# A change to a kernel

A Trainium2 kernel in raw Bass for eight cores. Each change is traced through the code before it is run; then its result is given, and at the end why.

## The inputs

From the reference program:

~~~python
D_MODEL = 1024
BATCH = 1
SEQ = 1024
DEPTH = 2
DEC_BATCH = 8
DEC_SEQ = 4
PAST_LEN = 512
PAGE_SIZE = 128
N_A_LAYERS = DEPTH // 2
N_B_LAYERS = DEPTH - N_A_LAYERS
SSM_GROUP = 16
SSM_GROUPS = D_MODEL // SSM_GROUP
SSM_STATE = 64
DT_MIN = 0.001
DT_MAX = 0.1
N_HEADS = 8
HEAD_DIM = D_MODEL // (2 * N_HEADS)
V_DIM = 2 * HEAD_DIM
Q_DIM = N_HEADS * 2 * HEAD_DIM
KV_DIM = Q_DIM + N_HEADS * V_DIM
D_FF = 4 * D_MODEL
NUM_BUCKETS = 32
MAX_DISTANCE = 128
Q_BLOCK = 128
N_MOD = 6
ALPHA = (2.0 * DEPTH) ** 0.25
BETA = (8.0 * DEPTH) ** -0.25
LN_EPS = 1e-5
NEG_INF = -1e30
kernel_name = "yoco_s5_diffattn_decoder_step"
~~~

The reference program's inputs, by name, type and shape, before any split over the cores:

~~~text
x_prompt: float32 [1, 1024, 1024]
x_sample: float32 [8, 4, 1024]
state_ssm_re: float32 [1, 8, 64, 64]
state_ssm_im: float32 [1, 8, 64, 64]
cache_k: float32 [40, 128, 8, 2, 64]
cache_v: float32 [40, 128, 8, 128]
page_table: int32 [8, 4]
c_prompt: float32 [1, 1024]
c_sample: float32 [8, 1024]
rel_bias: float32 [32, 8]
w_ada: float32 [2, 1024, 6144]
b_ada: float32 [2, 6144]
ln_g: float32 [2, 2, 1024]
ln_b: float32 [2, 2, 1024]
ssm_lam_re: float32 [1, 64, 64]
ssm_lam_im: float32 [1, 64, 64]
ssm_log_dt: float32 [1, 64]
ssm_b_re: float32 [1, 64, 64, 16]
ssm_b_im: float32 [1, 64, 64, 16]
ssm_c_re: float32 [1, 64, 16, 64]
ssm_c_im: float32 [1, 64, 16, 64]
ssm_d: float32 [1, 1024]
ssm_w_glu_a: float32 [1, 1024, 1024]
ssm_w_glu_b: float32 [1, 1024, 1024]
w_ada_kv: float32 [1024, 2048]
b_ada_kv: float32 [2048]
w_kv: float32 [1024, 2048]
attn_w_q: float32 [1, 1024, 1024]
attn_lam: float32 [1, 4, 64]
attn_subln_g: float32 [1, 128]
attn_w_o: float32 [1, 1024, 1024]
mlp_w1: float32 [2, 1024, 4096]
mlp_w2: float32 [2, 4096, 1024]
~~~

## The kernel

This version passes the check below. Parts that the changes do not touch are left out, as marked.

~~~python
import math
from contextlib import ExitStack, contextmanager
import numpy as np
# ... lines 4 to 10 stand in the diff
P = 128
D = 1024
KT = D // P
SEQ = 1024
NCORES = 8
NB, ST = 1, 4
NS = 8
NT = SEQ + NS
OWN = SEQ // NCORES
OT = OWN + NS
NCH = 3
CH = NT // NCH
LASTP = SEQ - 2 * CH
NC2 = 1 + NB
G, GC, NP = 64, 16, 64
GB = P // GC
L = 8
NCK = SEQ // L
H, HD, VD = 8, 64, 128
DFF = 4096
PAGE = 128
# ... lines 32 to 37 stand in the diff
NEG = -1e30
LAM_INIT = 0.8 - 0.6 * math.exp(-0.3)
NMOD = 14
WC = 256
# ... lines 42 to 48 left out
NPT = EIS + 1
class Chain:
    def __init__(self, eng, sem):
        self.eng, self.sem, self.n, self.base = eng, sem, 0, 0
# ... lines 53 to 56 left out
    def turn(self, i, per_turn, before=0):
# ... lines 58 to 92 left out
def params_block(nc, a, m):
    MAG = 12582912.0
    with ExitStack() as c:
        sb = lambda n, s, d=F32: c.enter_context(nc.sbuf_tensor(n, s, d, side="right"))
# ... lines 97 to 101 left out
        rows = sb("prows", [G, NPT, P])
# ... lines 103 to 112 left out
        signal = c.enter_context(semaphores(nc))
        S = lambda n: signal(n)
# ... lines 115 to 136 left out
        for half, (x, y) in enumerate((("ssm_c_re", "ssm_c_im"), ("ssm_c_im", "ssm_c_re"))):
# ... lines 138 to 141 left out
        for half, (x, y) in enumerate((("state_ssm_re", "state_ssm_im"), ("state_ssm_im", "state_ssm_re"))):
# ... lines 143 to 407 left out
    layer, first = divmod(2 * D + n * WC, 6 * D)
    w = a["w_ada"][layer] if layer < 2 else a["w_ada_kv"]
    return w.rearrange("(k p) n -> p k n", p=P)[:, :, first:first + WC]
def ssm_block(nc, a, m):
    with ExitStack() as c:
        sb = lambda n, s, d=F32: c.enter_context(nc.sbuf_tensor(n, s, d, side="right"))
        signal = c.enter_context(semaphores(nc))
        S = lambda n: signal(n)
# ... lines 416 to 424 left out
        low, tz = sb("low", [2 * GC + NC2, GB * (2 * L - 1) * GC]), sb("tz", [P, GB, P])
# ... lines 426 to 432 left out
        before = sb("before", [P, GB, NCK + 1])
# ... lines 434 to 436 left out
        x_in, xs_in, tz_in = S("s_x_in"), S("s_xs_in"), S("s_tz_in")
# ... lines 438 to 450 stand in the diff
        def turns(engine, turn):
# ... lines 452 to 454 left out
        def _(sp):
# ... lines 456 to 493 left out
        def _(pool):
# ... lines 495 to 516 left out
        def _(act):
# ... lines 518 to 529 left out
            def turn(i, s, last):
# ... lines 531 to 545 left out
                act.activation(gys.rearrange("b t (g h) -> b g t h", h=GC),
                               m.ps[0:NB, 2, :].rearrange("b (g t h) -> b g t h", h=GC, t=ST),
# ... lines 548 to 557 stand in the diff
                act.wait_ge(arow_out[n], 16 * (ADA_SLOTS // 4))
        @blk.tensor
        def _(pe):
            pe.sem_inc(g_turned, 1)
# ... lines 562 to 572 left out
            def turn(i, s, last):
# ... lines 574 to 589 left out
                pe.wait_ge(u_out, i + 1)
                for g in range(GB):
                    q = pe.matmul(m.ps[0:GC, 2 + g // 4, (g % 4) * P:(g % 4 + 1) * P], bcur[:, g, :], v1[:, g, 0:L, :],
# ... lines 593 to 599 stand in the diff
                pe.wait_ge(kb_ready, i + 1)
# ... lines 601 to 618 left out
                pe.wait_ge(xs_out, i + 2)
                for t in range(L):
                    pe.transpose(bank(0, t), gy[:, t, :], m.ident[:])
                for t in range(ST):
# ... lines 623 to 629 stand in the diff
            q.then_inc(st_done, 1)
        @blk.vector
        def _(v):
# ... lines 633 to 639 stand in the diff
                v1, h0cur, h0xcur = v1s[:, s], h0s[:, s], h0xs[:, s]
                gsl = bass.ds(i * GB, GB)
# ... lines 642 to 655 left out
            def turn(i, s, last):
# ... lines 657 to 666 left out
                halves = slice(0, NP), slice(NP, P)
# ... lines 668 to 689 left out
                tt(ss[:, :, gsl].rearrange("p b g -> p g b"), t1,
                   m.ps[:, 6, 0:GB * NB].rearrange("p (g b) -> p g b", b=NB), ALU.add).then_inc(xs_out, 1)
# ... lines 692 to 705 stand in the diff
            assert ch.n == PER - first, ch.n
            v.wait_ge(st_done, 1)
            v.tensor_copy(sout[0], m.ps[0:G, 0, 0:P]).then_inc(st_copied, 1)
            v.wait_ge(st_done, 2)
# ... lines 710 to 749 stand in the diff
    w = LASTP if n == NCH - 1 else CH
    gp, gs = (m.modt[:, tile + gate * KT, b:b + 1] for b in range(NC2))
    xt = m.x[:, tile, :]
    if n == NCH - 1:
        ch(v.tensor_tensor(tmp, src[:, w:CH], gs.to_broadcast([P, NS]), ALU.mult))
        ch(v.tensor_tensor(xt[:, SEQ:NT], xt[:, SEQ:NT], tmp, ALU.add))
# ... lines 756 to 770 stand in the diff
        pe.wait_ge(summed, count)
        if i >= 1:
            pe.wait_ge(self.centred, i)
        pe.matmul(m.ps[:, 6, 0:CH], m.ones[:], m.xsum[:, chunk(i)], start=True, stop=True).then_inc(self.mean_done, 1)
    def centre(self, v, m, i):
        v.wait_ge(self.mean_done, i + 1)
        mean = m.ps[:, 6, 0:CH].rearrange("p (o t) -> p o t", o=1).to_broadcast([P, KT, CH])
        v.tensor_tensor(m.x[:, :, chunk(i)], m.x[:, :, chunk(i)], mean, ALU.subtract).then_inc(self.centred, 1)
    def square(self, act, m, i):
        act.wait_ge(self.centred, i + 1)
        act.activation(self.work(m, i), m.x[:, :, chunk(i)], ACT.Square).then_inc(self.squared, 1)
    def variance(self, pe, m, i):
# ... lines 783 to 785 left out
        work = self.work(m, i)
# ... lines 787 to 789 left out
    def deviation(self, act, m, i):
        act.wait_ge(self.var_done, i + 1)
        act.activation(m.xsum[:, chunk(i)], m.ps[:, 7, 0:CH], ACT.Sqrt, bias=m.eps[:]).then_inc(self.std_ready, 1)
    def scale(self, v, ch, m, i):
        v.wait_ge(self.std_ready, i + 1)
        ch(v.reciprocal(m.xsum[:, chunk(i)], m.xsum[:, chunk(i)]))
        rstd = m.xsum[:, chunk(i)].rearrange("p (o t) -> p o t", o=1).to_broadcast([P, KT, CH])
        v.tensor_tensor(m.x[:, :, chunk(i)], m.x[:, :, chunk(i)], rstd, ALU.mult).then_inc(self.scaled, 1)
# ... lines 798 to 830 stand in the diff
    bat = m.bat[:, 2 * KT:NMOD * KT].rearrange("p (t o) -> p t o", o=1).to_broadcast([P, LATE, NC2])
# ... lines 832 to 837 left out
    tt, ts = v.tensor_tensor, v.tensor_scalar
# ... lines 839 to 850 left out
def modulate(v, ch, m, dst, n, tiles=slice(0, KT)):
    parts = ((0, slice(0, OWN)), (1, slice(OWN, TW)))
    wide = lambda x, b, w: x[:, n, tiles, b:b + 1].to_broadcast([P, tiles.stop - tiles.start, w])
    for b, cols in parts:
        q = v.tensor_tensor(dst[:, tiles, cols], m.xo[:, tiles, cols], wide(m.cs, b, cols.stop - cols.start), ALU.mult)
    ch(q)
    for b, cols in parts:
        q = v.tensor_tensor(dst[:, tiles, cols], dst[:, tiles, cols], wide(m.cb, b, cols.stop - cols.start), ALU.add)
    return q
def first_layer_block(nc, a, m, st):
    with ExitStack() as c:
        signal = c.enter_context(semaphores(nc))
# ... lines 863 to 876 stand in the diff
        xrows = m.kt[:].rearrange("p h t -> p (h t)")[:, 0:SEQ // P * D].rearrange("p (t f) -> p t f", f=D)
        tiles = [(m.xsum[0:ST, 0:D], a["x_sample"].rearrange("b t f -> (b t) f"), SEQ, ST)]
# ... lines 879 to 881 left out
        row_bank = lambda t: 2 + 2 * (t % 3) if t < BEFORE else 6
# ... lines 883 to 890 stand in the diff
        ups = [[(f, n) for f in range(HK) for n in range(NCH)] for _ in range(TURNS)]
        ups[0] = [(f, n) for n in range(NCH) for f in range(HK)]
        downs = [[(t, n) for t in range(KT) for n in range(NCH)] for _ in range(TURNS)]
# ... lines 894 to 910 stand in the diff
        cols = lambda w: w.rearrange("(k p) n -> p k n", p=P)
        w1, w2, wk, wq = cols(a["mlp_w1"][0]), cols(a["mlp_w2"][0]), cols(a["w_kv"]), cols(a["attn_w_q"][0])
        def pieces(n):
            if n < W1:
                return glu_halves(a, st, n)
            if n < KV0:
                e, j = divmod(n - W1, 4)
                if j < 2:
                    parts, src = KT, w1[:, :, e * HK * P + j * WC:e * HK * P + (j + 1) * WC]
                else:
                    parts, src = HK, w2[:, e * HK:(e + 1) * HK, (j - 2) * 512:(j - 1) * 512]
            else:
# ... lines 923 to 929 stand in the diff
            for t, (dst, src, _, _) in enumerate(tiles):
                sp.dma_start(dst, src).then_inc(row_in[t], 16)
                if t == 3:
# ... lines 933 to 956 stand in the diff
            sp.dma_start(a["o_v_sample"].rearrange("b t h e -> (b t) (h e)"), m.v[row:row + ST, TT - 1, :]).then_inc(m.stored, 16)
            sp.dma_start(a["o_v_prompt"][0].rearrange("p h e -> p (h e)"), m.v[:, TT - 2, :]).then_inc(m.stored, 16)
            sp.wait_ge(values_in, 16)
            sp.wait_ge(m.stored, 64 + 32 + 32)
        @blk.gpsimd
        def _(pool):
            def add_up(order, g, x_in, count, summed):
# ... lines 964 to 967 left out
                else:
                    pool.wait_ge(summed, order.index((t - 1, n)) + 1)
                    pool.tensor_tensor(m.xsum[:, chunk(n)], m.xsum[:, chunk(n)], m.x[:, t, chunk(n)], ALU.add).then_inc(summed, 1)
            def add_glu(first, last):
                for p in range(first, last):
                    add_up(pairs, p, x_done, p + 1, glu_sums)
# ... lines 974 to 1014 stand in the diff
                act.wait_ge(pair_done, p + 1)
                if p >= 2:
                    act.wait_ge(pair_out, p - 1)
                act.activation(sig[:, p % 2], m.ps[:, 2 * (p % 3) + 1, 0:CH], ACT.Sigmoid).then_inc(sig_ready, 1)
            def squares(e, first, last):
# ... lines 1020 to 1083 stand in the diff
            def gate(p):
                t, n = pairs[p]
                v.wait_ge(sig_ready, p + 1)
                v.tensor_tensor(prod[:, p % 2], m.ps[:, 2 * (p % 3), 0:CH], sig[:, p % 2], ALU.mult).then_inc(pair_out, 1)
                v.wait_ge(pair_out, p + 1)
                gated_add(v, ch, m, prod[:, p % 2], 2, t, n, x_done, tmp[:])
# ... lines 1090 to 1098 stand in the diff
                    t, n = downs[e][g]
                    v.wait_ge(down_done, e * DOWN + g + 1)
                    gated_add(v, ch, m, m.ps[:, g % 6, 0:CH], 5, t, n, bank_free, tmp[:])
            def keep(first, last):
                for g in range(first, last):
                    n, what, t, ck = groups[g]
# ... lines 1105 to 1113 left out
                    elif what == "v":
                        if s == 0 and t == TT - 1:
                            v.wait_ge(m.stored, 64 + 32)
                        q = v.tensor_copy(m.v[:, t, s * WC:(s + 1) * WC], m.ps[:, g % 6, 0:WC])
                    else:
# ... lines 1119 to 1125 stand in the diff
            v.sem_inc(mods_read, 1)
            for n in range(NCH):
                v.wait_ge(rows_copied, tiles_for[n])
                if n == NCH - 1:
                    v.wait_ge(pads, 1)
# ... lines 1131 to 1152 stand in the diff
            v.wait_ge(gained, 1)
            add(0, 0, DOWN)
# ... lines 1155 to 1159 left out
            norm1.centre(v, m, 0)
            add(LAST, 10, 14)
# ... lines 1162 to 1176 stand in the diff
            ch(v.tensor_tensor(m.xo[:], m.xo[:], coef(32), ALU.add))
            modulate(v, ch, m, m.oh, 3).then_inc(modulated, 1)
# ... lines 1179 to 1196 stand in the diff
                for j in range(2):
                    glu_half(p, j)
            def bank(e, g):
                if e * TURN + g >= 6:
                    pe.wait_ge(bank_free, e * TURN + g - 5)
                else:
                    pe.wait_ge(pair_out, len(pairs) - 2 + g // 2)
                return m.ps[:, g % 6, 0:CH]
# ... lines 1205 to 1230 stand in the diff
                    q = pe.transpose(m.ps[0:n, 6 + h // 4, (h % 4) * P:(h % 4 + 1) * P], m.kt[:, h, first:first + n], m.ident[:])
                q.then_inc(turned, 1)
            def project(first, last):
                for g in range(first, last):
                    n, what, t, ck = groups[g]
                    if g == first_q:
                        pe.wait_ge(kv_free, end[KS - 1])
                        turn_keys(P, SEQ - P)
# ... lines 1239 to 1250 stand in the diff
                        pe.wait_ge(kv_free, g - 5)
                    else:
                        pe.wait_ge(bank_free, TURNS * TURN + g - 5)
# ... lines 1254 to 1265 stand in the diff
            def turn_row(t):
                src, _, _, n = tiles[t]
# ... lines 1268 to 1284 left out
            for t in range(BEFORE, len(tiles)):
                turn_row(t)
# ... lines 1287 to 1301 stand in the diff
            norm0.variance(pe, m, 2)
            up(0, 4, UP)
# ... lines 1304 to 1322 left out
def backwards(x):
    step, n = x.ap[-1]
    return bass.AP(x.tensor, x.offset + (n - 1) * step, [*x.ap[:-1], [-step, n]])
def attention_block(nc, a, m):
    with ExitStack() as c:
        sb = lambda n, s, d=F32: c.enter_context(nc.sbuf_tensor("t_" + n, s, d, side="right"))
        signal = c.enter_context(semaphores(nc))
        S = lambda n: signal("t_" + n)
        KB = SEQ // P
        HS = H * ST
        R, RH = P, P // H
# ... lines 1334 to 1361 left out
        ck = a["cache_k"].rearrange("n p h c d -> (n p) (h c d)")
# ... lines 1363 to 1601 left out
def layer_block(nc, a, m):
    with ExitStack() as c:
        sb = lambda n, s, d=F32: c.enter_context(nc.sbuf_tensor("e_" + n, s, d, side="right"))
        signal = c.enter_context(semaphores(nc))
        S = lambda n: signal("e_" + n)
        raw = sb("raw", [P, RING, KT * WC])
        FT = DFF // P
        TPS = WC // P
        hid, relu = sb("hid", [P, FT, TW]), sb("relu", [P, 2, TPS, TW])
        work, sums, std, gain = sb("work", [P, KT, TW]), sb("sums", [P, KT, TW]), sb("std", [P, 2, TW]), sb("gain", [P, 1])
        rows, srows = sb("rows", [P, D]), sb("srows", [ST, D])
        landed = [S(f"landed{i}") for i in range(RING)]
        used, squared, summed, deviated, ready = S("used"), S("squared"), S("summed"), S("deviated"), S("ready")
        added, relu_ready, hid_ready, y_ready, chain = S("added"), S("relu"), S("hid"), S("y"), S("dve")
        half_done, turned, copied, heads_set, inverse, spread = (
            S("half_done"), S("turned"), S("copied"), S("heads_set"), S("inverse"), S("spread"))
# ... lines 1618 to 1786 left out
def program(nc, a):
    with ExitStack() as c:
        sb = lambda n, s, d=F32: c.enter_context(nc.sbuf_tensor(n, s, d))
        m = Mem()
        m.stored = c.enter_context(nc.semaphore("outputs_stored"))
        m.ps = c.enter_context(nc.psum_tensor("ps", [P, 8, 512], F32))
# ... lines 1793 to 1798 left out
        with ExitStack() as held, ExitStack() as keys:
            with ExitStack() as ch:
                with ExitStack() as c1:
# ... lines 1802 to 1809 left out
                    m.spread = sb1("spread", [P, 2, G])
# ... lines 1811 to 1817 stand in the diff
                m.xo, m.oh = sbh(held, "xo", [P, KT, OT]), sbh(held, "oh", [P, KT, OT])
                m.pair = sbh(held, "pair", [P, 4, CH])
                m.q = m.pair[:].rearrange("p n t -> p (n t)")[:, 0:H * OT].rearrange("p (h t) -> p h t", t=OT)
                xv = sbh(keys, "xv", [P, (KT + 1) * NT])
# ... lines 1822 to 1828 stand in the diff
                first_layer_block(nc, a, m, st)
# ... lines 1830 to 1853 left out
    own.update(c_valid=valid, c_keymask=keymask)
    return {name + "_in": np.ascontiguousarray(x) for name, x in own.items()}
def kernel(**inputs):
# ... lines 1857 to 1873 left out
    for name, _ in _OUTS:
        parts = [x["out_" + name] for x in r]
# ... lines 1876 to 1880 left out
~~~

## The check

Each version is built for the chip and then run in the instruction-level simulator with its race detector on. The run must end, and the outputs must be finite and agree with the reference within bounds. A version can fail by a data race, a semaphore race, a deadlock, NaN or inf, wrong values, a read of memory that it has not written, or a refusal by the build. The simulator fills memory that was never written with NaN and refuses most reads of bytes that still belong to an earlier tile.

## Change 1, to the kernel above

~~~diff
--- before.py
+++ after.py
@@ -4,7 +4,6 @@
 import concourse.bass as bass
 from concourse import mybir
 F32 = mybir.dt.float32
-F32R = mybir.dt.float32r
 I32 = mybir.dt.int32
 ALU = mybir.AluOpType
 ACT = mybir.ActivationFunctionType
@@ -32,6 +31,7 @@
 PAST = 512
 NPG = PAST // PAGE
 RING = 12
+SLOTS1 = 8
 TW = OWN + ST
 ALPHA = (2.0 * 2) ** 0.25
 LN_EPS = 1e-5
@@ -438,13 +438,13 @@
         y_done = S("s_y_done")
         u_turned, w_turned, k_done, xx_done, g_turned, st_done = (
             S("s_u_turned"), S("s_w_turned"), S("s_k_done"), S("s_xx_done"), S("s_g_turned"), S("s_st_done"))
-        u_out, w_out, gelu_out, g_hi = S("s_u_out"), S("s_w_out"), S("s_gelu"), S("s_g_hi")
-        gen, kb_ready, pq_ready, xs_out, g_lo, st_copied = (S("s_gen"), S("s_kb"), S("s_pq"), S("s_xs_out"), S("s_g_lo"), S("s_st_cp"))
+        u_out, w_out, gelu_out, h_out = S("s_u_out"), S("s_w_out"), S("s_gelu"), S("s_h_out")
+        gen, kb_ready, pq_ready, xs_out, st_copied = (S("s_gen"), S("s_kb"), S("s_pq"), S("s_xs_out"), S("s_st_cp"))
         rot_ready, rot_used, zero_ready = S("s_rot"), S("s_rot_used"), S("s_zero")
         dve_chain, pool_chain = S("s_dve"), S("s_pool")
         zeros = [(u[:, :, NCK:NU], 0.0), (kb, 0.0), (before[:, :, 0:1], 0.0),
                  (es[:, :, 0:1], 0.0), (ec[:, :, 0:1], 1.0),
-                 (m.hhi[:, :, SEQ + ST:NT].bitcast(F32), 0.0), (m.hlo[:, :, SEQ + ST:NT].bitcast(F32), 0.0)]
+                 (m.h[:, :, SEQ + ST:NT], 0.0)]
         blk = c.enter_context(nc.Block())
         UNITS = ADA_PER // 2
         row_bank = lambda unit: 3 if unit % UNITS == 1 else 7
@@ -548,10 +548,10 @@
                                ACT.Gelu_apprx_tanh).then_inc(gelu_out, 1)
                 keep_row(units[2])
                 act.wait_ge(g_turned, i + 2)
-                act.copy(m.hhi[:, bass.ds(i, 1), 0:SEQ].rearrange("p o (c t) -> p (o t) c", t=L),
+                act.copy(m.h[:, bass.ds(i, 1), 0:SEQ].rearrange("p o (c t) -> p (o t) c", t=L),
                          m.ps[:, 0:2, :].rearrange("p u (t c) -> p (u t) c", c=NCK))
-                act.copy(m.hhi[:, bass.ds(i, 1), SEQ:SEQ + ST].rearrange("p o (b t) -> p (o t) b", t=ST),
-                         m.ps[:, 6, 0:ST].rearrange("p (t b) -> p t b", b=NB)).then_inc(g_hi, 1)
+                act.copy(m.h[:, bass.ds(i, 1), SEQ:SEQ + ST].rearrange("p o (b t) -> p (o t) b", t=ST),
+                         m.ps[:, 6, 0:ST].rearrange("p (t b) -> p t b", b=NB)).then_inc(h_out, 1)
             regroup(0)
             turns(act, turn)
             for n in range(2):
@@ -593,7 +593,8 @@
                                   start=True, stop=True)
                 q.then_inc(k_done, 1)
                 pe.wait_ge(w_out, i + 1)
-                pe.wait_ge(g_lo, i + 1)
+                if i >= 1:
+                    pe.wait_ge(h_out, i)
                 for g in range(GB):
                     pe.matmul(bank(0, g), w[:, g, :], u[:, g, 0:NCK], start=True, stop=True)
                 pe.wait_ge(xs_out, i + 1)
@@ -623,7 +624,7 @@
                     q = pe.transpose(m.ps[:, 6, t * NB:(t + 1) * NB], gys[:, t, :], m.ident[0:NB, 0:NB])
                 q.then_inc(g_turned, 1)
             turns(pe, turn)
-            pe.wait_ge(g_lo, KT + 1)
+            pe.wait_ge(h_out, KT)
             pe.transpose(m.ps[0:G, 0, 0:P], last_state[:], m.ident[:]).then_inc(st_done, 1)
             for b in range(NB):
                 q = pe.transpose(m.ps[0:G, 1 + b // 4, (b % 4) * P:(b % 4 + 1) * P], ss[:, b, :], m.ident[:])
@@ -633,7 +634,6 @@
             ch = Chain(v, dve_chain)
             tt = v.tensor_tensor
             v.sem_inc(rot_used, 1)
-            v.sem_inc(g_lo, 1)
             v.sem_inc(xs_out, 1)
             v.wait_ge(zero_ready, len(zeros))
             def generate(i, s):
@@ -692,14 +692,6 @@
                 v.wait_ge(xs_out, i + 2)
                 if not last:
                     generate(i + 1, 1 - s)
-                v.wait_ge(g_hi, i + 1)
-                for dst, src in (
-                    (lambda x: x[:, bass.ds(i, 1), 0:SEQ].rearrange("p o (c t) -> p (o t) c", t=L),
-                     m.ps[:, 0:2, :].rearrange("p u (t c) -> p (u t) c", c=NCK)),
-                    (lambda x: x[:, bass.ds(i, 1), SEQ:SEQ + ST].rearrange("p o (b t) -> p (o t) b", t=ST),
-                     m.ps[:, 6, 0:ST].rearrange("p (t b) -> p t b", b=NB))):
-                    q = tt(dst(m.hlo), src, dst(m.hhi).bitcast(F32), ALU.subtract)
-                q.then_inc(g_lo, 1)
             generate(0, 0)
             first, PER = ch.n, 12
             turns(v, turn)
@@ -710,40 +702,20 @@
             v.tensor_copy(sout[1], m.ps[0:G, 1, 0:P]).then_inc(st_copied, 1)
 class Stream:
     def __init__(self, nc, c, name):
-        sb = lambda n, d=F32: c.enter_context(nc.sbuf_tensor(f"{name}_{n}", [P, 2, KT * WC], d))
-        self.raw, self.hi, self.lo = sb("wraw"), sb("whi", F32R), sb("wlo", F32R)
+        self.raw = c.enter_context(nc.sbuf_tensor(f"{name}_wraw", [P, SLOTS1, KT * WC], F32))
         signal = c.enter_context(semaphores(nc))
-        self.landed = [signal(f"{name}_landed0"), signal(f"{name}_landed1")]
-        self.hi_ready, self.lo_ready = signal(f"{name}_hi_ready"), signal(f"{name}_lo_ready")
+        self.landed = [signal(f"{name}_landed{n}") for n in range(SLOTS1)]
     def load(self, sp, n, pieces, free=None, count=None):
-        if n >= 2:
-            sp.wait_ge(free or self.lo_ready, count or n - 1)
+        if n >= SLOTS1:
+            sp.wait_ge(free, count)
         for dst, src in pieces:
-            sp.dma_start(dst, src).then_inc(self.landed[n % 2], 16)
+            sp.dma_start(dst, src).then_inc(self.landed[n % SLOTS1], 16)
     def landed_by(self, n):
-        glu = min(n, KT - 2 + n % 2)
-        return 32 * (glu // 2 + 1) + 16 * (n // 2 - glu // 2)
-    def cut_hi(self, act, n, done=None, count=None, slot=None):
-        slot = n if slot is None else slot
-        act.wait_ge(self.landed[slot % 2], self.landed_by(slot))
-        if done is not None:
-            act.wait_ge(done, count)
-        act.copy(self.hi[:, n % 2], self.raw[:, slot % 2]).then_inc(self.hi_ready, 1)
-    def cut_lo(self, pool, n, slot=None):
-        slot = n if slot is None else slot
-        pool.wait_ge(self.hi_ready, n + 1)
-        pool.tensor_tensor(self.lo[:, n % 2], self.raw[:, slot % 2], self.hi[:, n % 2].bitcast(F32),
-                           ALU.subtract).then_inc(self.lo_ready, 1)
-    def wait_landed(self, pe, slot):
-        pe.wait_ge(self.landed[slot % 2], self.landed_by(slot))
-    def wait_cut(self, pe, n):
-        pe.wait_ge(self.lo_ready, n + 1)
+        return sum(32 if i < KT else 16 for i in range(n % SLOTS1, n + 1, SLOTS1))
+    def wait_landed(self, pe, n):
+        pe.wait_ge(self.landed[n % SLOTS1], self.landed_by(n))
     def parts(self, n, k):
-        return tuple(x[:, n % 2].rearrange("p (k n) -> p k n", k=k) for x in (self.hi, self.lo))
-def three_pass(pe, out, lhs, rhs, first, last):
-    pe.matmul(out, lhs[0], rhs[0], start=first, stop=False)
-    pe.matmul(out, lhs[1], rhs[0], start=False, stop=False)
-    return pe.matmul(out, lhs[0], rhs[1], start=False, stop=last)
+        return self.raw[:, n % SLOTS1].rearrange("p (k n) -> p k n", k=k)
 def chunk(n):
     return slice(n * CH, (n + 1) * CH)
 def gated_add(v, ch, m, src, gate, tile, n, free, tmp):
@@ -756,15 +728,15 @@
     v.scalar_tensor_tensor(xt[:, n * CH:n * CH + w], src[:, 0:w], gp, xt[:, n * CH:n * CH + w],
                            ALU.mult, ALU.add).then_inc(free, 1)
 def glu_halves(a, st, t):
-    view = st.raw[:, t % 2].rearrange("p (h k n) -> p h k n", h=2, n=P)
+    view = st.raw[:, t % SLOTS1].rearrange("p (h k n) -> p h k n", h=2, n=P)
     return [(view[:, h], w[0].rearrange("(k p) n -> p k n", p=P)[:, :, t * P:(t + 1) * P])
             for h, w in enumerate((a["ssm_w_glu_a"], a["ssm_w_glu_b"]))]
 class Norm:
-    def __init__(self, S, name, n, pool_tiles):
-        self.n, self.pool_tiles = n, pool_tiles
+    def __init__(self, S, name, n):
+        self.n = n
         (self.mean_done, self.centred, self.squared, self.var_done, self.std_ready, self.scaled, self.samples_ready,
-         self.h_ready, self.hi_ready, self.pool_low, self.dve_low) = (S(f"{name}_{step}") for step in (
-             "mean", "centred", "squared", "var", "std", "scaled", "samples", "h", "hi", "pool_low", "dve_low"))
+         self.h_ready) = (S(f"{name}_{step}") for step in (
+             "mean", "centred", "squared", "var", "std", "scaled", "samples", "h"))
     def work(self, m, i):
         return m.kt[:, :, chunk(i)]
     def mean(self, pe, m, i, summed, count):
@@ -798,33 +770,20 @@
         if i == NCH - 1:
             v.wait_ge(self.scaled, NCH)
             coef = lambda x: x[:, self.n, :, 1:NC2].to_broadcast([P, KT, NS])
-            dst = self.work(m, i)[:, :, LASTP:CH]
+            dst = m.h[:, :, SEQ:NT]
             ch(v.tensor_tensor(dst, m.x[:, :, SEQ:NT], coef(m.cs), ALU.mult))
             v.tensor_tensor(dst, dst, coef(m.cb), ALU.add).then_inc(self.samples_ready, 1)
     def modulate(self, act, m, i):
         act.wait_ge(self.scaled, i + 1)
         width = LASTP if i == NCH - 1 else CH
-        work = self.work(m, i)
         for k in range(KT):
-            q = act.activation(work[:, k, 0:width], m.x[:, k, i * CH:i * CH + width], ACT.Identity,
+            q = act.activation(m.h[:, k, i * CH:i * CH + width], m.x[:, k, i * CH:i * CH + width], ACT.Identity,
                                scale=m.cs[:, self.n, k, 0:1], bias=m.cb[:, self.n, k, 0:1])
         q.then_inc(self.h_ready, 1)
-        act.wait_ge(self.h_ready, i + 1)
+    def wait_input(self, pe, i):
+        pe.wait_ge(self.h_ready, i + 1)
         if i == NCH - 1:
-            act.wait_ge(self.samples_ready, 1)
-        act.copy(m.hhi[:, :, chunk(i)], work).then_inc(self.hi_ready, 1)
-    def low(self, engine, m, i, tiles, done):
-        engine.wait_ge(self.hi_ready, i + 1)
-        engine.tensor_tensor(m.hlo[:, tiles, chunk(i)], self.work(m, i)[:, tiles], m.hhi[:, tiles, chunk(i)].bitcast(F32),
-                             ALU.subtract).then_inc(done, 1)
-    def low_pool(self, pool, m, i):
-        self.low(pool, m, i, slice(0, self.pool_tiles), self.pool_low)
-    def low_dve(self, v, m, i):
-        self.low(v, m, i, slice(self.pool_tiles, KT), self.dve_low)
-    def wait_input(self, pe, i):
-        if self.pool_tiles:
-            pe.wait_ge(self.pool_low, i + 1)
-        pe.wait_ge(self.dve_low, i + 1)
+            pe.wait_ge(self.samples_ready, 1)
 def modulations(v, ch, m):
     tt, ts = v.tensor_tensor, v.tensor_scalar
     LATE = (NMOD - 2) * KT
@@ -863,14 +822,14 @@
         S = lambda n: signal("f_" + n)
         tmp = c.enter_context(nc.sbuf_tensor("f_tmp", [P, NS], F32, side="right"))
         sig, prod = m.pair[:, 0:2], m.pair[:, 2:4]
-        relu, sq = m.pair[:, 0:2], m.pair[:, 2:4]
+        relu, RELU = m.pair, 4
         pair_done, sig_ready, pair_out, x_done, glu_sums = S("pair"), S("sig"), S("pair_out"), S("x_done"), S("glu_sums")
-        up_done, down_done, relu_ready, bank_free, hid_hi, hid_lo, mlp_sums, gained = (
-            S("up"), S("down"), S("relu"), S("free"), S("hid_hi"), S("hid_lo"), S("mlp_sums"), S("gained"))
+        up_done, down_done, relu_ready, bank_free, mlp_sums, gained = (
+            S("up"), S("down"), S("relu"), S("free"), S("mlp_sums"), S("gained"))
         done, kv_free, half_added, values_in = S("done"), S("kv_free"), S("half"), S("values_in")
         turned, copied = S("turned"), S("copied")
         modulated, chain = S("modulated"), S("dve")
-        norm0, norm1 = Norm(S, "n0", 0, 3), Norm(S, "n1", 1, 0)
+        norm0, norm1 = Norm(S, "n0", 0), Norm(S, "n1", 1)
         rows_turned, rows_copied, pads, arows_in, arows_turned, mods_read = (
             S("rows_turned"), S("rows_copied"), S("pads"), S("arows_in"), S("arows_turned"), S("mods_read"))
         LATE = (NMOD - 2) * KT
@@ -883,8 +842,9 @@
         tiles_for = [1 + -(-min(SEQ, (n + 1) * CH) // P) for n in range(NCH)]
         arows = m.tail[0:LATE, 0:NC2 * P].rearrange("r (b f) -> r b f", b=NC2)
         blk = c.enter_context(nc.Block())
-        pairs = [(t, n) for t in range(KT - 2) for n in range(NCH)]
-        pairs += [(t, n) for n in range(NCH) for t in range(KT - 2, KT)]
+        pairs = [(t, n) for t in range(KT - 4) for n in range(NCH)]
+        pairs += [(t, n) for n in range(NCH) for t in range(KT - 4, KT)]
+        ready_at = [pairs.index((KT - 1, n)) + 1 for n in range(NCH)]
         glu_end = [max(p for p, (t, _) in enumerate(pairs) if t == tile) + 1 for tile in range(KT)]
         HK, TURNS, UP, DOWN = 4, DFF // (4 * P), 4 * NCH, KT * NCH
         TURN = UP + DOWN
@@ -894,17 +854,14 @@
         downs[-1] = [(t, n) for n in range(NCH) for t in range(KT)]
         W1, LAST = KT, TURNS - 1
         KV0 = W1 + 4 * TURNS
-        khi, klo = m.kk[:, 0], m.kk[:, 1]
         up_end = lambda e, half: max(g for g, (f, _) in enumerate(ups[e]) if f // 2 == half) + 1
-        last_a = max(g for g, (t, _) in enumerate(downs[-1]) if t < KT // 2) + 1
+        down_end = lambda e, half: max(g for g, (t, _) in enumerate(downs[e]) if t // (KT // 2) == half) + 1
         TT, KS, QS, TPS = SEQ // P + 1, D // WC, D // WC, WC // P
         order = [("k", s) for s in range(KS)] + [(what, s) for s in range(KS) for what in ("q", "v")]
         SLOTS = len(order)
         place = {x: n for n, x in enumerate(order)}
-        cut_of = {n: KV0 + sum(what != "q" for what, _ in order[:n]) for n, (what, _) in enumerate(order) if what != "q"}
-        groups = [(n, "k", t, ck) for ck in range(NCH) for n in range(2) for t in range(TPS)]
-        groups += [(n, what, t, ck) for n, (what, _) in enumerate(order) if n >= 2
-                   for ck in range(NCH if what == "k" else 1) for t in range(TT if what == "v" else TPS)]
+        groups = [(n, "k", t, ck) for ck in range(NCH) for n in range(KS) for t in range(TPS)]
+        groups += [(n, what, t, 0) for n, (what, _) in enumerate(order) if n >= KS for t in range(TT if what == "v" else TPS)]
         end = [max(g for g, x in enumerate(groups) if x[0] == n) + 1 for n in range(SLOTS)]
         first_q = groups.index((place["q", 0], "q", 0, 0))
         rows = m.v[:, TT - 1, :]
@@ -923,7 +880,16 @@
                 what, s = order[n - KV0]
                 s += KS * (what == "v")
                 parts, src = KT, (wq if what == "q" else wk)[:, :, s * WC:(s + 1) * WC]
-            return [(st.raw[:, n % 2].rearrange("p (k n) -> p k n", k=parts), src)]
+            return [(st.parts(n, parts), src)]
+        def freed(n):
+            if n < W1:
+                return pair_done, glu_end[n]
+            if n < KV0:
+                e, j = divmod(n - W1, 4)
+                if j < 2:
+                    return up_done, e * UP + up_end(e, j)
+                return down_done, e * DOWN + down_end(e, j - 2)
+            return done, end[n - KV0]
         @blk.sync
         def _(sp):
             st.load(sp, 0, pieces(0))
@@ -933,24 +899,11 @@
                     for b in range(NC2):
                         sp.dma_start(arows[:, b, :], a["s_mod"][b].rearrange("(r f) -> r f", f=P)).then_inc(arows_in, 16)
                     st.load(sp, 1, pieces(1))
-            def load_projection(n):
-                before = n - 2
-                if before < 0:
-                    st.load(sp, KV0 + n, pieces(KV0 + n))
-                elif order[before][0] == "q":
-                    st.load(sp, KV0 + n, pieces(KV0 + n), done, end[before])
+            for n in range(2, KV0 + SLOTS):
+                if n < SLOTS1:
+                    st.load(sp, n, pieces(n))
                 else:
-                    st.load(sp, KV0 + n, pieces(KV0 + n), st.lo_ready, cut_of[before] + 1)
-            for n in range(2, KV0):
-                st.load(sp, n, pieces(n))
-            for n in range(place["v", 0] + 2):
-                load_projection(n)
-            sp.wait_ge(copied, 1)
-            sp.dma_start(a["o_k_prompt"][0].rearrange("p h c d -> p (h c d)"), rows).then_inc(m.stored, 16)
-            sp.wait_ge(copied, 2)
-            sp.dma_start(a["o_k_sample"].rearrange("b t h c d -> (b t) (h c d)"), m.tail[32:32 + ST]).then_inc(m.stored, 16)
-            for n in range(place["v", 0] + 2, SLOTS):
-                load_projection(n)
+                    st.load(sp, n, pieces(n), *freed(n - SLOTS1))
             sp.wait_ge(kv_free, end[SLOTS - 1])
             row = P - NS
             sp.dma_start(m.vn, m.v[row:row + ST, TT - 1, :]).then_inc(values_in, 16)
@@ -974,41 +927,9 @@
             def add_mlp(first, last):
                 for g in range(first, last):
                     add_up(downs[-1], g, bank_free, LAST * TURN + UP + g + 1, mlp_sums)
-            def hidden_low(e, first, last):
-                for g in range(first, last):
-                    f, n = ups[e][g]
-                    pool.wait_ge(hid_hi, e * UP + g + 1)
-                    pool.tensor_tensor(klo[:, f, chunk(n)], sq[:, g % 2], khi[:, f, chunk(n)].bitcast(F32),
-                                       ALU.subtract).then_inc(hid_lo, 1)
             pool.memset(m.x[:, :, SEQ + ST:NT], 0.0).then_inc(pads, 1)
-            st.cut_lo(pool, 1)
-            for t in range(KT - 2):
-                add_glu(t * NCH, (t + 1) * NCH)
-                st.cut_lo(pool, t + 2)
-            add_glu(18, 22)
-            norm0.low_pool(pool, m, 0)
-            st.cut_lo(pool, W1)
-            add_glu(22, 24)
-            st.cut_lo(pool, W1 + 1)
-            norm0.low_pool(pool, m, 1)
-            hidden_low(0, 0, 4)
-            norm0.low_pool(pool, m, 2)
-            for e in range(TURNS):
-                if e > 0:
-                    st.cut_lo(pool, W1 + 4 * e + 1)
-                half = up_end(e, 0)
-                hidden_low(e, 4 if e == 0 else 0, half)
-                st.cut_lo(pool, W1 + 4 * e + 2)
-                hidden_low(e, half, UP)
-                st.cut_lo(pool, W1 + 4 * e + 3)
-                if e < LAST:
-                    st.cut_lo(pool, W1 + 4 * e + 4)
-            add_mlp(0, last_a)
-            st.cut_lo(pool, KV0)
-            add_mlp(last_a, DOWN)
-            for n in range(1, SLOTS):
-                if n in cut_of:
-                    st.cut_lo(pool, cut_of[n], KV0 + n)
+            add_glu(0, len(pairs))
+            add_mlp(0, DOWN)
         @blk.scalar
         def _(act):
             def sigmoid(p):
@@ -1020,64 +941,48 @@
                 for g in range(first, last):
                     f, n = ups[e][g]
                     act.wait_ge(up_done, e * UP + g + 1)
-                    act.activation(relu[:, g % 2], m.ps[:, g % 6, 0:CH], ACT.Relu).then_inc(relu_ready, 1)
-                    act.wait_ge(bank_free, e * TURN + g + 1)
-                    act.copy(khi[:, f, chunk(n)], sq[:, g % 2]).then_inc(hid_hi, 1)
+                    if g >= RELU:
+                        act.wait_ge(bank_free, e * TURN + g - RELU + 1)
+                    elif e == 0:
+                        act.wait_ge(pair_out if g < 2 else x_done, len(pairs) - 1 + g % 2)
+                    act.activation(relu[:, g % RELU], m.ps[:, g % 6, 0:CH], ACT.Relu).then_inc(relu_ready, 1)
             def keep_rows(first, last):
                 for t in range(first, last):
                     _, _, start, n = tiles[t]
                     act.wait_ge(rows_turned, t + 1)
                     act.mul(m.x[:, :, start:start + n], m.ps[:, row_bank(t):row_bank(t) + 2, :].rearrange("p u (k q) -> p (u k) q", q=P)[:, :, 0:n],
                             ALPHA).then_inc(rows_copied, 1)
-            keep_rows(0, 2)
-            st.cut_hi(act, 0)
-            keep_rows(2, 5)
-            st.cut_hi(act, 1)
-            keep_rows(5, len(tiles))
-            for p in range(21):
+            keep_rows(0, len(tiles))
+            for p in range(ready_at[0] + 1):
                 sigmoid(p)
-                if p + 1 in glu_end:
-                    st.cut_hi(act, pairs[p][0] + 2, pair_done, p + 1)
             norm0.square(act, m, 0)
-            sigmoid(21)
+            sigmoid(ready_at[0] + 1)
             norm0.deviation(act, m, 0)
             norm0.modulate(act, m, 0)
-            st.cut_hi(act, W1, pair_done, glu_end[KT - 2])
-            sigmoid(22)
+            for p in range(ready_at[0] + 2, ready_at[1] + 1):
+                sigmoid(p)
             norm0.square(act, m, 1)
-            sigmoid(23)
-            st.cut_hi(act, W1 + 1, pair_done, glu_end[KT - 1])
+            sigmoid(ready_at[1] + 1)
             norm0.deviation(act, m, 1)
             norm0.modulate(act, m, 1)
+            for p in range(ready_at[1] + 2, len(pairs)):
+                sigmoid(p)
+            squares(0, 0, 1)
             norm0.square(act, m, 2)
-            squares(0, 0, 4)
+            squares(0, 1, 3)
             norm0.deviation(act, m, 2)
             norm0.modulate(act, m, 2)
-            for e in range(TURNS):
-                if e > 0:
-                    st.cut_hi(act, W1 + 4 * e + 1, down_done, e * DOWN)
-                half = up_end(e, 0)
-                squares(e, 4 if e == 0 else 0, half)
-                st.cut_hi(act, W1 + 4 * e + 2, up_done, e * UP + half)
-                squares(e, half, UP)
-                st.cut_hi(act, W1 + 4 * e + 3, up_done, (e + 1) * UP)
-                if e < LAST:
-                    st.cut_hi(act, W1 + 4 * e + 4, down_done, e * DOWN + DOWN // 2)
-            norm1.square(act, m, 0)
-            norm1.deviation(act, m, 0)
-            norm1.modulate(act, m, 0)
-            norm1.square(act, m, 1)
-            st.cut_hi(act, KV0, down_done, LAST * DOWN + last_a)
-            norm1.deviation(act, m, 1)
-            st.cut_hi(act, KV0 + 1, down_done, TURNS * DOWN)
-            norm1.modulate(act, m, 1)
-            norm1.square(act, m, 2)
-            norm1.deviation(act, m, 2)
-            norm1.modulate(act, m, 2)
-            held_by = {cut_of[n]: end[n] for n in cut_of}
-            for n in range(2, SLOTS):
-                if n in cut_of:
-                    st.cut_hi(act, cut_of[n], done, held_by[cut_of[n] - 2], KV0 + n)
+            squares(0, 3, UP)
+            for e in range(1, TURNS):
+                squares(e, 0, UP)
+            for n in range(NCH):
+                norm1.square(act, m, n)
+                norm1.deviation(act, m, n)
+                norm1.modulate(act, m, n)
+            act.wait_ge(copied, 1)
+            act.dma_start(a["o_k_prompt"][0].rearrange("p h c d -> p (h c d)"), rows).then_inc(m.stored, 16)
+            act.wait_ge(copied, 2)
+            act.dma_start(a["o_k_sample"].rearrange("b t h c d -> (b t) (h c d)"), m.tail[32:32 + ST]).then_inc(m.stored, 16)
         @blk.vector
         def _(v):
             ch = Chain(v, chain)
@@ -1090,9 +995,8 @@
             def hidden(e, first, last):
                 for g in range(first, last):
                     v.wait_ge(relu_ready, e * UP + g + 1)
-                    if e * UP + g >= 2:
-                        v.wait_ge(hid_lo, e * UP + g - 1)
-                    v.scalar_tensor_tensor(sq[:, g % 2], m.ps[:, g % 6, 0:CH], 0.0, relu[:, g % 2], ALU.max,
+                    f, n = ups[e][g]
+                    v.scalar_tensor_tensor(m.kk[:, e % 2, f, chunk(n)], m.ps[:, g % 6, 0:CH], 0.0, relu[:, g % RELU], ALU.max,
                                            ALU.mult).then_inc(bank_free, 1)
             def add(e, first, last):
                 for g in range(first, last):
@@ -1119,7 +1023,6 @@
                         v.tensor_copy(m.q[:, s * TPS + t, OWN:TW], m.ps[:, g % 6, OWN:TW])
                         q = v.tensor_copy(backwards(m.q[:, s * TPS + t, 0:OWN]), m.ps[:, g % 6, 0:OWN])
                     q.then_inc(kv_free, 1)
-            st.cut_lo(v, 0)
             v.wait_ge(arows_turned, 1)
             v.wait_ge(m.stored, 64)
             modulations(v, ch, m)
@@ -1131,22 +1034,23 @@
                 gate(n)
                 if n == 0:
                     coefficients(v, ch, m)
-            for p in range(NCH, 21):
+            for p in range(NCH, ready_at[0] + 1):
                 gate(p)
             norm0.centre(v, m, 0)
-            gate(21)
+            gate(ready_at[0] + 1)
             norm0.scale(v, ch, m, 0)
+            for p in range(ready_at[0] + 2, ready_at[1] + 1):
+                gate(p)
             norm0.centre(v, m, 1)
-            norm0.low_dve(v, m, 0)
-            gate(22)
-            gate(23)
+            gate(ready_at[1] + 1)
             norm0.scale(v, ch, m, 1)
+            for p in range(ready_at[1] + 2, len(pairs)):
+                gate(p)
+            hidden(0, 0, 1)
             norm0.centre(v, m, 2)
-            norm0.low_dve(v, m, 1)
-            hidden(0, 0, 4)
+            hidden(0, 1, 3)
             norm0.scale(v, ch, m, 2)
-            norm0.low_dve(v, m, 2)
-            hidden(0, 4, UP)
+            hidden(0, 3, UP)
             for k in range(KT):
                 q = v.tensor_scalar(m.x[:, k, :], m.x[:, k, :], m.lna[:, k:k + 1], m.lna[:, 32 + k:32 + k + 1], ALU.mult, ALU.add)
             q.then_inc(gained, 1)
@@ -1162,15 +1066,12 @@
             norm1.scale(v, ch, m, 0)
             add(LAST, 14, 18)
             norm1.centre(v, m, 1)
-            norm1.low_dve(v, m, 0)
             add(LAST, 18, 22)
             norm1.scale(v, ch, m, 1)
             add(LAST, 22, DOWN)
             norm1.centre(v, m, 2)
-            norm1.low_dve(v, m, 1)
             keep(0, 4)
             norm1.scale(v, ch, m, 2)
-            norm1.low_dve(v, m, 2)
             ch(v.tensor_copy(m.xo[:], m.x[:, :, NT - OT:NT]))
             coef = lambda o: m.lna[:, o + KT:o + 2 * KT].rearrange("p (k o) -> p k o", o=1).to_broadcast([P, KT, OT])
             ch(v.tensor_tensor(m.xo[:], m.xo[:], coef(0), ALU.mult))
@@ -1179,18 +1080,16 @@
             keep(4, len(groups))
         @blk.tensor
         def _(pe):
-            halves = lambda x: [x[:, h * KT * P:(h + 1) * KT * P].rearrange("p (k n) -> p k n", n=P) for h in range(2)]
             def glu_half(p, j):
                 t, n = pairs[p]
-                st.wait_cut(pe, t)
+                st.wait_landed(pe, t)
                 if p >= 3:
                     pe.wait_ge(pair_out, p - 2)
                 elif p >= 1:
                     pe.wait_ge(rows_copied, BEFORE)
-                hi, lo = halves(st.hi[:, t % 2]), halves(st.lo[:, t % 2])
+                w = st.parts(t, 2 * KT)[:, j * KT:(j + 1) * KT]
                 for k in range(KT):
-                    q = three_pass(pe, m.ps[:, 2 * (p % 3) + j, 0:CH], (hi[j][:, k], lo[j][:, k]),
-                                   [x[:, k, chunk(n)] for x in (m.hhi, m.hlo)], k == 0, k == KT - 1)
+                    q = pe.matmul(m.ps[:, 2 * (p % 3) + j, 0:CH], w[:, k], m.h[:, k, chunk(n)], start=(k == 0), stop=(k == KT - 1))
                 if j == 1:
                     q.then_inc(pair_done, 1)
             def glu(p):
@@ -1205,26 +1104,26 @@
             def up(e, first, last):
                 for g in range(first, last):
                     f, n = ups[e][g]
-                    st.wait_cut(pe, W1 + 4 * e + f // 2)
+                    st.wait_landed(pe, W1 + 4 * e + f // 2)
                     if e == 0 and f == 0:
                         norm0.wait_input(pe, n)
                     w = st.parts(W1 + 4 * e + f // 2, KT)
                     out = bank(e, g)
                     for k in range(KT):
-                        q = three_pass(pe, out, [x[:, k, (f % 2) * P:(f % 2 + 1) * P] for x in w],
-                                       [x[:, k, chunk(n)] for x in (m.hhi, m.hlo)], k == 0, k == KT - 1)
+                        q = pe.matmul(out, w[:, k, (f % 2) * P:(f % 2 + 1) * P], m.h[:, k, chunk(n)],
+                                      start=(k == 0), stop=(k == KT - 1))
                     q.then_inc(up_done, 1)
             def down(e, first, last):
                 for g in range(first, last):
                     t, n = downs[e][g]
-                    st.wait_cut(pe, W1 + 4 * e + 2 + t // 4)
+                    st.wait_landed(pe, W1 + 4 * e + 2 + t // 4)
                     w = st.parts(W1 + 4 * e + 2 + t // 4, HK)
                     out = bank(e, UP + g)
                     for k in range(HK):
                         if t == 0:
-                            pe.wait_ge(hid_lo, e * UP + ups[e].index((k, n)) + 1)
-                        q = three_pass(pe, out, [x[:, k, (t % 4) * P:(t % 4 + 1) * P] for x in w],
-                                       [x[:, k, chunk(n)] for x in (khi, klo)], k == 0, k == HK - 1)
+                            pe.wait_ge(bank_free, e * TURN + ups[e].index((k, n)) + 1)
+                        q = pe.matmul(out, w[:, k, (t % 4) * P:(t % 4 + 1) * P], m.kk[:, e % 2, k, chunk(n)],
+                                      start=(k == 0), stop=(k == HK - 1))
                     q.then_inc(down_done, 1)
             def turn_keys(n, first):
                 for h in range(H):
@@ -1239,12 +1138,8 @@
                         pe.wait_ge(copied, 1)
                         turn_keys(ST, SEQ)
                         pe.wait_ge(modulated, 1)
-                    if what == "q":
-                        st.wait_landed(pe, KV0 + n)
-                        w = st.raw[:, (KV0 + n) % 2].rearrange("p (k n) -> p k n", k=KT)
-                    else:
-                        st.wait_cut(pe, cut_of[n])
-                        w = st.parts(cut_of[n], KT)
+                    st.wait_landed(pe, KV0 + n)
+                    w = st.parts(KV0 + n, KT)
                     if what == "k" and n == 0 and t == 0:
                         norm1.wait_input(pe, ck)
                     if g >= 6:
@@ -1254,12 +1149,11 @@
                     start = t * P if t < TT - 1 else NT - P
                     cols_ = slice(t * P, (t + 1) * P)
                     for k in range(KT):
-                        x = (m.hhi, m.hlo)
                         ends = k == 0, k == KT - 1
                         if what == "k":
-                            q = three_pass(pe, m.ps[:, g % 6, 0:CH], [y[:, k, cols_] for y in w], [y[:, k, chunk(ck)] for y in x], *ends)
+                            q = pe.matmul(m.ps[:, g % 6, 0:CH], w[:, k, cols_], m.h[:, k, chunk(ck)], start=ends[0], stop=ends[1])
                         elif what == "v":
-                            q = three_pass(pe, m.ps[:, g % 6, 0:WC], [y[:, k, start:start + P] for y in x], [y[:, k, :] for y in w], *ends)
+                            q = pe.matmul(m.ps[:, g % 6, 0:WC], m.h[:, k, start:start + P], w[:, k, :], start=ends[0], stop=ends[1])
                         else:
                             q = pe.matmul(m.ps[:, g % 6, 0:TW], w[:, k, cols_], m.oh[:, k, 0:TW], start=ends[0], stop=ends[1])
                     q.then_inc(done, 1)
@@ -1287,15 +1181,20 @@
                 p, j = divmod(t - BEFORE + 2, 2)
                 glu_half(p, j)
             glu_half(3, 1)
-            for p in range(4, 21):
+            for p in range(4, ready_at[0] + 1):
                 glu(p)
-            norm0.mean(pe, m, 0, glu_sums, pairs.index((KT - 1, 0)) + 1)
-            glu(21)
+            norm0.mean(pe, m, 0, glu_sums, ready_at[0])
+            for p in range(ready_at[0] + 1, ready_at[0] + 3):
+                glu(p)
             norm0.variance(pe, m, 0)
-            glu(22)
-            norm0.mean(pe, m, 1, glu_sums, pairs.index((KT - 1, 1)) + 1)
-            glu(23)
+            for p in range(ready_at[0] + 3, ready_at[1] + 1):
+                glu(p)
+            norm0.mean(pe, m, 1, glu_sums, ready_at[1])
+            for p in range(ready_at[1] + 1, ready_at[1] + 3):
+                glu(p)
             norm0.variance(pe, m, 1)
+            for p in range(ready_at[1] + 3, len(pairs)):
+                glu(p)
             up(0, 0, 1)
             norm0.mean(pe, m, 2, glu_sums, len(pairs))
             up(0, 1, 4)
@@ -1811,7 +1710,7 @@
                     with nc.sbuf_tensor("arows", [NC2, 2, D], F32, side="right") as m.arows:
                         with nc.sbuf_tensor("wada", [P, 2 * NSL, KT, WC], F32, side="right") as m.wada:
                             params_block(nc, a, m)
-                    m.hhi, m.hlo = (ch.enter_context(nc.sbuf_tensor(n, [P, KT, NT], F32R)) for n in ("hhi", "hlo"))
+                    m.h = ch.enter_context(nc.sbuf_tensor("h", [P, KT, NT], F32))
                     ssm_block(nc, a, m)
                 st = Stream(nc, ch, "first")
                 sbh = lambda stack, n, s, d=F32: stack.enter_context(nc.sbuf_tensor(n, s, d, side="right"))
@@ -1822,7 +1721,7 @@
                 m.x = xv[:, 0:KT * NT].rearrange("p (k t) -> p k t", t=NT)
                 m.xsum = xv[:, KT * NT:(KT + 1) * NT]
                 m.v = xv[:, 0:(SEQ // P + 1) * D].rearrange("p (t f) -> p t f", f=D)
-                m.kk = sbh(keys, "kk", [P, 2, H // 2, NT], F32R)
+                m.kk = sbh(keys, "kk", [P, 2, H // 2, NT])
                 m.kt = nc.alloc_sbuf_tensor_at("kt", [P, H, NT], F32, offset=nc.sbuf_top)
                 m.tail = sbh(keys, "tail", [P, D])
                 m.vn = m.tail[0:ST]
~~~

### Trace

1. The hunks, in order.
   - `F32R` goes and `SLOTS1 = 8` is added.
   - ssm: `g_hi`/`g_lo` become `h_out`. `m.h` replaces `m.hhi`/`m.hlo`. The DVE subtraction at the end of a turn goes.
   - `Stream`: one raw tensor of 8 slots, 8 `landed` semaphores, no cuts and no `three_pass`.
   - `Norm`: `modulate` and the sample columns write `m.h`; `wait_input` waits on `h_ready` and `samples_ready`.
   - First layer: `relu` has 4 slots in `m.pair`. `pairs` and `groups` are reordered, `freed(n)` is new, and the hidden product goes straight into `m.kk`.
   - Two key stores move to ACT, single fp32 matmuls replace the triples, and `m.h` and `m.kk` are allocated as F32.

2. Space. Before, `hhi` and `hlo` took 2·8·1032·4 = 66048 bytes and the stream 49152. Now `h` takes 33024 and the stream 8·2048·4 = 65536. The sum falls from 115200 to 98560. `kt` is placed at `nc.sbuf_top` after the stream, so it moves down by 16640 bytes. Left-side allocations made after `ch` closes are not printed.

3. Does the PE overwrite banks 0, 1 or 6 before ACT has copied them into `m.h`? ACT waits `g_turned, i + 2` and increments `h_out` on the second copy. Turn i of the PE waits `h_out, i` before `bank(0, g)`, so turn 3 needs three finished copies. This stands where `g_lo` stood. The tail waits `h_out, KT` = 8 before bank 0. ACT is a strict FIFO, so the first copy is also done.

4. Is `if i >= 1` safe? `bass.ds(i, 1)` and the separate `s` and `last` hint that i may be a run-time value in some turns; `turns` is left out. If i is an integer, turn 0 skips a needless wait. If the test is taken as true, the wait is for 0 and passes. A refusal would rest on an unprinted line.

5. DVE lost its wait on `g_hi`, which had told it that the PE finished turn i. Could it overwrite `before` or `ss` early? `xs_out, i + 1` orders the PE's xx matmuls, and `xx_done` comes after the PE's earlier turn in its order. The DVE waits that consume `k_done` and `xx_done` are left out, so the buffers are only partly visible. No printed write shows a lost order.

6. Stream counts. `landed_by(0)` = 32, `landed_by(8)` = 32+16 = 48, `landed_by(16)` = 64. GLU loads issue two DMAs, later ones a single DMA. W1 = 8, KV0 = 40, SLOTS = 12, so n runs to 51. Load 8 waits `pair_done` 3 and load 11 waits 12. Load 12 waits `glu_end[4]`: pairs 12, 16, 20, so 21. Load 16 reuses slot 8 and waits `up_done` 10 (turn 0 is n-major). Load 48 waits `done, end[0]` = 18. Each reuse waits for the last reader. That reader had waited for the full count, so no two tenants of a slot share an unfinished count.

7. `m.h` is now overwritten in place. Does a GLU matmul still read chunk 0? Pairs 12..15 are chunk 0 of tiles 4..7, so `ready_at` = 16, 20, 24. `mean(0)` waits `glu_sums` 16, after `x_done` 16 and so after `pair_done` 16. Then come `centred`, `std_ready`, `scaled`, and only then `modulate`. Chunk 1 follows from 20, chunk 2 from 24. Sample columns 1024..1031 are written after `scaled` 3, prompt columns 688..1023 by ACT, so the two writers are disjoint. In `norm1` all ups precede the last downs on the PE.

8. Deadlock around those points. PE: glu to 16, mean 0, glu 17, 18, variance 0, glu 19, 20, mean 1, glu 21, 22, variance 1, glu 23. Glu 18 needs `pair_out` 16, which gate 15 gives. DVE has gate 16, centre 0, gate 17, scale 0. ACT has sigmoid 16, square 0, sigmoid 17, deviation 0. Gate 17 gives 18, which glu 20 needs. Glu 22 needs 20, already met before centre 1. Glu 23 needs 21, from gate 20. For chunk 2, `up(0,0,1)` precedes mean 2, `squares(0,0,1)` precedes square 2, and `hidden(0,0,1)` precedes centre 2. `squares(0,1,3)` needs groups 1 and 2, which are issued before variance 2. It runs through.

9. `relu` slots over `sig`/`prod`. In turn 0, g=0 waits `pair_out` 23 (gate 22 read sig 0) and g=1 waits 24. g=2 waits `x_done` 23 (product 0 consumed) and g=3 waits 24. g=4 waits `bank_free` 1, g=11 waits 8. Does turn 1, g<4, lack a wait? It waits `up_done`, whose matmul waited `bank_free` 36-5 = 31, past turn 0's twelve hidden products. Closed through the PE.

10. Hidden into `kk[:, e % 2]`: down with t==0 waits `bank_free` at e·36 + index + 1. For e=1, (k=3, n=2) that is 48. Later t reuse these values. Turn 2 rewrites half 0 after DVE's add of turn 0 waited for its `down_done`.

11. DVE scales `m.x` by `lna` after `hidden(0,3,UP)`. Has ACT finished reading it in `modulate(2)`? `low_dve` used to prove this. Now group 8 of up waits `h_ready` 3, and `relu_ready` 12 follows it. Closed.

12. Key groups: 8 per chunk for 4 weight slots, 24 in all. `first_q` = 24 and `end[KS - 1]` = 24, so keys are complete before `turn_keys`. The wait at n=0, t=0 covers each chunk for the later slots in PE order. `keep(0,4)` writes chunk 0 of `kt` while `norm1` chunk 2 squares use chunk 2: disjoint, and variance 0 is already done. q goes into `m.q` over `m.pair` after DVE's last relu read.

13. Key stores on ACT wait `copied` 1 and 2 after all of norm1. Modulate 2 needs scale 2, which follows `keep(0,4)` and needs only chunk 0. DVE's v tile 8 waits `m.stored` 96 before it overwrites `rows`. SP's v stores come later. No cycle, and SP no longer stalls its weight loads on `copied`.

14. Operands. GLU weights use 16 blocks of 128, down weights 4 of 512, outputs are 344 or 256 wide, inside one bank. Both operands are plain fp32, replacing the split parts, so values do not lose accuracy. `scalar_tensor_tensor` takes one PSUM tensor and one SBUF tensor. The Trainium skill's "PSUM — Partial Sum Buffer" allows one PSUM tensor input.

15. Forecast: the riskiest new access is the in-place write of `m.h` by `modulate`, closed by `mean(pe, m, 0, glu_sums, ready_at[0])` and its like for chunks 1 and 2. What stays open is the `i >= 1` test and the DVE wait lost in ssm, both resting on lines left out. No printed line leads to a failure, so a pass is expected.

Verdict before the run: it passes the check (chance of passing: 77 in 100).

### Result

The version passed the check. It also gave the right result on a Trainium2 chip.

## Why change 1 passed

A near version failed with a data race:

~~~text
RaceCondition: Single-core race (core 0)
WRITE(kt_3526) without proper synchronization with prior op WRITE(xv) which is Pool instruction #377, but this WRITE is only synchronized with Pool instructions through #376. The current op is SDMA packets on HWDGE queue of SP (qSPDynamicHW) engines 0,1,2,3,4,5,6,7,8,9,10,11,12,13,14,15 (#186 on engine 0).
Prior Instruction I-3653 :  PL Memset out=[dt.float32@xv_set+1028:[[9288, 128], [1032, 8], [1, 4]]] mode=Const constant=0  update:S[f_pads]++1
[cut]
~~~

From that version to this one:

~~~diff
--- before.py
+++ after.py
@@ -944,4 +944,6 @@
                     if g >= RELU:
                         act.wait_ge(bank_free, e * TURN + g - RELU + 1)
+                    elif e == 0:
+                        act.wait_ge(pair_out if g < 2 else x_done, len(pairs) - 1 + g % 2)
                     act.activation(relu[:, g % RELU], m.ps[:, g % 6, 0:CH], ACT.Relu).then_inc(relu_ready, 1)
             def keep_rows(first, last):
@@ -995,5 +997,5 @@
                     v.wait_ge(relu_ready, e * UP + g + 1)
                     f, n = ups[e][g]
-                    v.scalar_tensor_tensor(m.kk[:, f, chunk(n)], m.ps[:, g % 6, 0:CH], 0.0, relu[:, g % RELU], ALU.max,
+                    v.scalar_tensor_tensor(m.kk[:, e % 2, f, chunk(n)], m.ps[:, g % 6, 0:CH], 0.0, relu[:, g % RELU], ALU.max,
                                            ALU.mult).then_inc(bank_free, 1)
             def add(e, first, last):
@@ -1121,5 +1123,5 @@
                         if t == 0:
                             pe.wait_ge(bank_free, e * TURN + ups[e].index((k, n)) + 1)
-                        q = pe.matmul(out, w[:, k, (t % 4) * P:(t % 4 + 1) * P], m.kk[:, k, chunk(n)],
+                        q = pe.matmul(out, w[:, k, (t % 4) * P:(t % 4 + 1) * P], m.kk[:, e % 2, k, chunk(n)],
                                       start=(k == 0), stop=(k == HK - 1))
                     q.then_inc(down_done, 1)
@@ -1720,5 +1722,5 @@
                 m.xsum = xv[:, KT * NT:(KT + 1) * NT]
                 m.v = xv[:, 0:(SEQ // P + 1) * D].rearrange("p (t f) -> p t f", f=D)
-                m.kk = sbh(keys, "kk", [P, H // 2, NT])
+                m.kk = sbh(keys, "kk", [P, 2, H // 2, NT])
                 m.kt = nc.alloc_sbuf_tensor_at("kt", [P, H, NT], F32, offset=nc.sbuf_top)
                 m.tail = sbh(keys, "tail", [P, D])
~~~

The easiest place to break was the double size of `m.kk`, although the low halves `klo` are gone. `m.kt` is placed by hand at `offset=nc.sbuf_top`, right after `kk` is allocated. The code does not print what `sbuf_top` means; the likely reading is the lowest right-side address, so `kt` starts on `kk`.

The sizes fit: `[P, 2, H // 2, NT]` is 2·4·1032·4 = 33024 bytes per partition, exactly `[P, H, NT]`. With `[P, H // 2, NT]` it is 16512, and the upper 16512 bytes of `kt` would fall on `xv`. The SP row loads through `xrows` then hit the pads that Pool clears with `m.x[:, :, SEQ + ST:NT]`. The message names that pair: an SP DMA write of `kt_3526` against the memset of `xv`. The line `sbh(keys, "kk", [P, 2, H // 2, NT])` keeps `kt` inside `kk`.

Sharing with `kk` is itself ordered. `work` uses `kt` columns of one chunk. Hidden chunk 2 needs `h_ready` 3, after variance 2. In the last turn `downs[-1]` runs chunk by chunk, so `norm1.square` overwrites a chunk only after its downs have been summed.

The near diff also adds waits for `relu` over `sig` and `prod` and the `e % 2` index; the printed message names neither.

The trace in hindsight. The trace reached the pass without the main risk: it never saw that `kt` lies on `kk`. Step 2 is false: "kt is placed at `nc.sbuf_top` after the stream, so it moves down by 16640 bytes". By the message and sizes it follows `kk` on the right side, likely unmoved by the stream. Step 14 is false: "outputs are 344 or 256 wide"; the q output is `0:TW`, 132 wide. Step 6 says "Load 16 reuses slot 8"; the ring has slots 0 to 7, and load 16 reuses slot 0 (`n % SLOTS1`), last held by load 8, whose `up_done` 10 it waits for.

Steps 7, 8, 9 and 11 carry the sound part; their counts 16, 20, 24, 31 and 12 recount correctly. Step 12 compared `kt` chunks only with `kt`, not with `kk`. Steps 4 and 5 rested on left-out lines; the pass settles both for this build in the simulator, and the chip run gave the right result.

To carry over. When a change frees or reshapes a tensor beside one placed by hand with `alloc_sbuf_tensor_at`, work out which bytes the placed tensor covers, and check its length and every use against the tensors beneath it.
